# A change to a kernel

A Trainium2 kernel in raw Bass. Each change is traced through the code before it is run; then its result is given, and at the end why.

## The inputs

From the reference program:

~~~python
D_MODEL = 1024
BATCH = 1
SEQ = 1024
DEPTH = 2
CHUNK = 64
EPS = 1e-6
NEG = -1e30
N_EVEN = (DEPTH + 1) // 2
N_ODD = DEPTH // 2
SSD_HEADS = 16
SSD_HEAD_DIM = 64
SSD_INNER = SSD_HEADS * SSD_HEAD_DIM
SSD_GROUPS = 2
SSD_HPG = SSD_HEADS // SSD_GROUPS
SSD_STATE = 128
SSD_GN = SSD_GROUPS * SSD_STATE
SSD_XBC = SSD_INNER + 2 * SSD_GN
SSD_CONV = 4
ML_HEADS = 4
ML_QK_DIM = 128
ML_V_DIM = 256
ML_QK = ML_HEADS * ML_QK_DIM
ML_INNER = ML_HEADS * ML_V_DIM
ML_CONV = 4
DA_HEADS = 8
DA_QK_DIM = 64
DA_V_DIM = 2 * DA_QK_DIM
DA_QK = DA_HEADS * 2 * DA_QK_DIM
DA_INNER = DA_HEADS * DA_V_DIM
Q_BLOCK = 128
ALIBI_SLOPES = tuple(2.0 ** (-8.0 * (h + 1) / DA_HEADS) for h in range(DA_HEADS))
AB_SIZES = (SSD_INNER, SSD_XBC, SSD_HEADS, ML_INNER, ML_QK, ML_QK, ML_INNER, ML_HEADS, ML_HEADS, ML_INNER)
AB_SPLITS = tuple(int(s) for s in np.cumsum(AB_SIZES)[:-1])
AB_COLS = int(sum(AB_SIZES))
AB_OUT = SSD_INNER + ML_INNER
C_COLS = int(sum(C_SIZES))
~~~

The reference program's inputs, by name, type and shape:

~~~text
x: float32 [1, 1024, 1024]
ab_norm_g: float32 [1, 1024]
ab_w_in: float32 [1, 1024, 6680]
ab_ssd_conv_w: float32 [1, 4, 1536]
ab_ssd_conv_b: float32 [1, 1536]
ab_dt_bias: float32 [1, 16]
ab_a_log: float32 [1, 16]
ab_d_skip: float32 [1, 16]
ab_ssd_norm_g: float32 [1, 1024]
ab_ml_conv_w: float32 [1, 4, 1024]
ab_ml_conv_b: float32 [1, 1024]
ab_i_bias: float32 [1, 4]
ab_f_bias: float32 [1, 4]
ab_ml_norm_g: float32 [1, 1024]
ab_w_out: float32 [1, 2048, 1024]
c_norm_g: float32 [1, 1024]
c_w_in: float32 [1, 1024, 4096]
c_lam_q1: float32 [1, 64]
c_lam_k1: float32 [1, 64]
c_lam_q2: float32 [1, 64]
c_lam_k2: float32 [1, 64]
c_subln_g: float32 [1, 128]
c_w_out: float32 [1, 1024, 1024]
final_norm_g: float32 [1024]
~~~

## The kernel

This version passes the check below. Parts that the changes do not touch are left out, as marked.

~~~python
from contextlib import ExitStack
import numpy as np
import concourse.bass as bass
from concourse import mybir
F32 = mybir.dt.float32
F32R = mybir.dt.float32r
BF16 = mybir.dt.bfloat16
ALU = mybir.AluOpType
ACT = mybir.ActivationFunctionType
AX = mybir.AxisListType
P = 128
SEQ = 1024
D = 1024
# ... lines 14 to 72 left out
PRODUCTS = {"1": ("B11", "11"), "2": ("B21", "12"), "3": ("B22", "s4"), "4": ("T4", "22"), "5": ("T1", "s1"),
            "6": ("T2", "s2"), "7": ("T3", "s3")}
ORDER = "1267543"
FIRST = (("B11", "11"), ("B21", "12"), ("B12", "11"), ("B22", "12"), ("B11", "s1"), ("D21", "22"), ("B12", "s1"), ("T3", "22"))
SLOTS = 3
def projection_ab(nc, x, w_in, rows, feat_cols, feat_out, tok_blocks, tok_out, gate_out):
    nrows = sum(r.shape[0] for r in rows)
    nf, nt = len(feat_cols), len(tok_blocks)
    nb = nf + nt
    HB, HK = BLK // 2, KT // 2
    kinds = "".join("f" * (n < nf) + "t" * (n < nt) for n in range(max(nf, nt)))
    number = [kinds[:n].count(kinds[n]) for n in range(nb)]
    tokens_upto = [kinds[:n].count("t") for n in range(nb)]
    after = lambda n, kind: n > 0 and kinds[n - 1] == kind
    F0 = len(FIRST)
    seq = lambda n, p: F0 + 7 * (n - 1) + ORDER.index(p) if n else p
    step_at = lambda s: (0, s) if s < F0 else ((s - F0) // 7 + 1, ORDER[(s - F0) % 7])
    split_of = lambda n, p: FIRST[p][0] if n == 0 else PRODUCTS[p][0]
    STEPS = F0 + 7 * (nb - 1)
    GAPS = CONV - 1
    with ExitStack() as ctx:
# ... lines 94 to 97 left out
        w_hi = [m.sb(f"w_hi{i}", [P, HK, HB], F32R) for i in range(SLOTS)]
        w_lo = [m.sb(f"w_lo{i}", [P, HK, HB], F32R) for i in range(SLOTS)]
# ... lines 100 to 124 left out
        pair = lambda s: [(bank[2 * j], bank[2 * j + 1]) for j in (s // 2 if s < F0 else (s - F0) % 4,)][0]
# ... lines 126 to 128 left out
        operand = lambda n, o: {"B11": b11, "T1": b11, "B12": b12, "T3": b12, "B21": b21, "T2": t2, "T4": t2,
                                "D21": t2, "B22": b22[n % 2]}[o] if (n, o) != (0, "T3") else b21
        b4 = lambda t: t[:, :].rearrange("p (a b) -> p a b", a=4)
        names = """rows_in x_landed0 x_landed1 x_landed2 x_landed3 b11_in b12_in b21_in b22_in0 b22_in1 g_landed ident_ok zeroed
                   rows_T cols_ok squared mean_ok rstd_ok diag_ok x_T d_h d_sum a_hi d_low
                   a_whi l_wlo d_sumw full a_p1 a_first d_out a_out a_tap tapped conv_ok silu_ok c_stored0 c_stored1
                   g_diff g_split g_split_lo g_full g_staged g_stored0 g_stored1
                   t_stored0 t_stored1 t_stored2 t_stored3 t_stored4 t_stored5 t_stored6 t_stored7""".split()
        S = {n: m.sem(n) for n in names}
        filled = lambda n, p, b: 2 * seq(n, p) + b + 1
        outs = lambda n, e, b: 14 * (n - 1) + 2 * e + b + 1
        C11, U2, U3, C22, U4, C21, C12 = range(7)
# ... lines 141 to 144 left out
        def _(sp):
# ... lines 146 to 149 left out
            def load_b(n, j, k):
# ... lines 151 to 153 left out
                if n == 1:
                    if o == "B22":
                        sp.wait_ge(S["x_T"], 2 * TILES)
                    else:
                        sp.wait_ge(S["l_wlo"], {"B11": 4, "B12": 6, "B21": 7}[o] + 1)
                        sp.wait_ge(S["d_sumw"], 2)
                elif n:
                    if o == "B22":
                        sp.wait_ge(S["l_wlo"], (seq(n - 2, "3") if n > 2 else 7) + 1)
                    else:
                        sp.wait_ge(S["l_wlo"], seq(n - 1, {"B11": "5", "B12": "7", "B21": "2"}[o]) + 1)
                    if o == "B21":
                        sp.wait_ge(S["d_sumw"], sum_at(n - 1, "T4"))
                sp.dma_start(operand(n, o)[:, :, :], src).then_inc(S[{"B11": "b11_in", "B12": "b12_in", "B21": "b21_in",
# ... lines 168 to 171 left out
            def store_tokens(n, i, k):
                func = tok_blocks[number[n]][1]
                for b in (0, 1):
                    if func == ACT.Copy:
                        sp.wait_ge(S["d_out"], outs(n, {(0, 0): C11, (1, 1): C22, (1, 0): C21, (0, 1): C12}[i, k], b))
# ... lines 177 to 183 left out
            load_x(1)
            at = 0
            for r in rows:
                sp.dma_start(row_in[at:at + r.shape[0], :], r).then_inc(S["rows_in"], 16)
                at += r.shape[0]
            load_x(2)
            load_x(3)
            load_b(0, 0, 0)
            load_b(0, 1, 0)
            load_x(4)
            load_x(5)
            load_b(0, 0, 1)
            load_b(0, 1, 1)
            load_x(6)
            load_x(7)
            with nc.allow_non_contiguous_dma(reason="24 gate columns"):
                for c, w, o in ((C_DT, SSD_HEADS, 0), (C_IG, 2 * ML_HEADS, SSD_HEADS)):
                    sp.dma_start(g_raw[:, 0:KT, o:o + w], w_in[:, c:c + w].rearrange("(k p) n -> p k n", p=P)
                                 ).then_inc(S["g_landed"], 16)
            def store_gates(s):
                sp.wait_ge(S["g_staged"], s + 1)
                sp.dma_start(gate_out[:, s * BLK:(s + 1) * BLK], g_st[s]).then_inc(S[f"g_stored{s}"], 16)
            store_gates(0)
            for n in range(nb):
                features = (lambda f: store_feature(n - 1, f)) if after(n, "f") else (lambda f: None)
                blocks = (lambda j, k: load_b(n + 1, j, k)) if n + 1 < nb else (lambda j, k: None)
                features(0)
                blocks(1, 1)
                blocks(0, 1)
                features(1)
                blocks(0, 0)
                features(2)
                if kinds[n] == "t":
                    store_tokens(n, 0, 0)
                blocks(1, 0)
                if n == 0:
                    store_gates(1)
                features(3)
                if kinds[n] == "t":
                    for i, k in ((1, 1), (1, 0), (0, 1)):
                        store_tokens(n, i, k)
            for s in (0, 1):
                sp.wait_ge(S[f"g_stored{s}"], 16)
                sp.wait_ge(S[f"c_stored{s}"], 16 * 2 * nf)
            for r in range(8):
                sp.wait_ge(S[f"t_stored{r}"], 16 * nt)
        @block.gpsimd
        def _(gp):
            identity(gp, ident, S["ident_ok"], 2)
            gp.memset(half[:, :], -0.5).then_inc(S["zeroed"], 1)
            gp.memset(out_raw[:, :, 0:GAPS], 0.0).then_inc(S["zeroed"], 1)
            gp.wait_ge(S["zeroed"], 1)
            def scale_of(t):
                r = rstd[:, t:t + 1]
                gp.wait_ge(S["squared"], t + 1)
                gp.tensor_scalar(r, sumsq[:, t:t + 1], 1.0 / D, EPS, ALU.mult, ALU.add).then_inc(S["mean_ok"], 1)
                gp.wait_ge(S["mean_ok"], t + 1)
                gp.tensor_tensor(r, r, half[:, :], ALU.pow).then_inc(S["rstd_ok"], 1)
            def diagonal(t):
                gp.wait_ge(S["rstd_ok"], t + 1)
                if t >= 2:
                    gp.wait_ge(S["x_T"], 2 * (t - 1))
                gp.tensor_tensor(diag[t % 2][:, :], ident[:, :], rstd[:, t:t + 1].broadcast_to([P, P]), ALU.mult
                                 ).then_inc(S["diag_ok"], 1)
            def low_weights(s):
                n, p = step_at(s)
                gp.wait_ge(S["a_whi"], s + 1)
                gp.tensor_tensor(w_lo[s % SLOTS][:, :, :], operand(n, split_of(n, p))[:, :, :],
                                 w_hi[s % SLOTS][:, :, :].bitcast(F32), ALU.subtract).then_inc(S["l_wlo"], 1)
            for t in range(4):
                scale_of(t)
                diagonal(t)
            low_weights(0)
            low_weights(1)
            scale_of(4)
            diagonal(4)
            scale_of(5)
            diagonal(5)
            scale_of(6)
            scale_of(7)
# ... lines 264 to 270 stand in the diff
            def square(t):
                act.wait_ge(S[f"x_landed{t % XIN}"], 16 * (t // XIN + 1))
                if t:
                    act.wait_ge(S["squared"], t)
                nc.scalar.activation(junk[:, :], x_in[t % XIN], ACT.Square, accum_out=sumsq[:, t:t + 1]).then_inc(S["squared"], 1)
            def high_early(t):
                ts = slice(t * P, (t + 1) * P)
                for i, (a, src) in enumerate((("11", raw_11), ("12", raw_12))):
                    act.wait_ge(S["d_h"], 2 * t + i + 1)
                    nc.scalar.copy(A[a][0][:, :, ts], src[:, :, ts]).then_inc(S["a_hi"], 1)
            def high_late(t):
                u = t - 4
                ts = slice(u * P, (u + 1) * P)
                act.wait_ge(S["d_h"], 2 * t + 1)
                nc.scalar.copy(A["22"][0][:, :, ts], h_f[t % 2][:, HK:KT, :]).then_inc(S["a_hi"], 1)
                for i, (a, src) in enumerate((("s1", s1_f[t % 2][:, :, :]), ("s3", h_f[t % 2][:, 0:HK, :]),
                                              ("s2", raw_11[:, :, ts]), ("s4", raw_12[:, :, ts]))):
                    act.wait_ge(S["d_sum"], 4 * u + i + 1)
                    nc.scalar.copy(A[a][0][:, :, ts], src).then_inc(S["a_hi"], 1)
            def high_weights(s):
                n, p = step_at(s)
                o = split_of(n, p)
                if o[0] in "TD":
                    act.wait_ge(S["d_sumw"], sum_at(n, o))
                elif o == "B22":
                    act.wait_ge(S[f"b22_in{n % 2}"], 16 * (n // 2 + 1))
                else:
                    act.wait_ge(S[{"B11": "b11_in", "B12": "b12_in", "B21": "b21_in"}[o]], 16 * (n + 1))
                if s >= SLOTS:
                    act.wait_ge(S["full"], 2 * (s - SLOTS + 1))
                nc.scalar.copy(w_hi[s % SLOTS][:, :, :], operand(n, o)[:, :, :]).then_inc(S["a_whi"], 1)
            def keep_first(n):
                for b in (0, 1):
                    act.wait_ge(S["full"], filled(n, "1", b))
                    if n == 1:
                        act.wait_ge(S["x_T"], 2 * 5)
                        act.wait_ge(S["squared"], 5)
                    else:
                        act.wait_ge(S["d_out"], outs(n - 1, U4, b))
                    nc.scalar.copy(p1[:, b, :], pair(seq(n, "1"))[b][:, :]).then_inc(S["a_p1"], 1)
            def keep_block0(q):
                i, k = divmod(q, 2)
                if q == 0:
                    act.wait_ge(S["d_low"], 28)
                for b in (0, 1):
                    act.wait_ge(S["full"], filled(0, 2 * q + 1, b))
                    nc.scalar.copy(area(i, k, b), pair(2 * q)[b][:, :]).then_inc(S["a_first"], 1)
            def first_tap(n, f):
                i = 4 * number[n] + f
                if n == 0 and f == 0:
                    act.wait_ge(S["zeroed"], 2)
                    act.wait_ge(S["g_stored0"], 16)
                if n:
                    act.wait_ge(S["d_out"], outs(n, C21 if f < 2 else C12, f % 2))
                else:
                    act.wait_ge(S["a_first"], 7 + f % 2)
                act.wait_ge(S[f"c_stored{f % 2}"], 16 * (2 * number[n] + f // 2))
                nc.scalar.activation(c_acc[f % 2][:, :], out_raw[:, f, 0:SEQ], ACT.Identity, scale=cols[:, i + KT:i + KT + 1],
                                     bias=cols[:, i + KT + CONV * FEAT_T:i + KT + CONV * FEAT_T + 1]).then_inc(S["a_tap"], 1)
            def silu(n, f):
                act.wait_ge(S["conv_ok"], 4 * number[n] + f + 1)
                nc.scalar.activation(c_acc[f % 2][:, :], c_acc[f % 2][:, :], ACT.Silu).then_inc(S["silu_ok"], 1)
            def gate_of_quarter(n, i, k, e):
                func = tok_blocks[number[n]][1]
                for b in (0, 1):
                    act.wait_ge(S["d_out"], outs(n, e, b))
                    if func != ACT.Copy:
                        nc.scalar.activation(area(i, k, b), area(i, k, b), func).then_inc(S["a_out"], 1)
            def keep_gates(s):
                act.wait_ge(S["g_full"], s + 1)
                if s == 0:
                    act.wait_ge(S["x_T"], 2 * 6)
                    act.wait_ge(S["squared"], 6)
                else:
                    act.wait_ge(S["d_low"], 28)
                nc.scalar.copy(g_st[s], g_bank[s][0:GATES, :]).then_inc(S["g_staged"], 1)
            square(0)
            square(1)
            square(2)
            high_early(0)
# ... lines 351 to 374 left out
            for s in range(F0, F0 + SLOTS):
# ... lines 376 to 380 left out
            for n in range(1, nb):
                for k, p in enumerate(ORDER):
                    s = seq(n, p)
# ... lines 384 to 392 left out
                    if kinds[n] == "t" and k in (2, 5, 6):
                        gate_of_quarter(n, *{2: (0, 0, C11), 5: (1, 1, C22), 6: (1, 0, C21)}[k])
# ... lines 395 to 397 left out
                    if s + SLOTS < STEPS:
                        high_weights(s + SLOTS)
            gate_of_quarter(nb - 1, 0, 1, C12)
        @block.vector
        def _(dve):
# ... lines 403 to 416 left out
            def low_early(t):
                ts = slice(t * P, (t + 1) * P)
                for i, (a, src) in enumerate((("11", raw_11), ("12", raw_12))):
                    dve.wait_ge(S["a_hi"], 2 * t + i + 1)
                    dve.tensor_tensor(A[a][1][:, :, ts], src[:, :, ts], A[a][0][:, :, ts].bitcast(F32), ALU.subtract
                                      ).then_inc(S["d_low"], 1)
            def sums_of_tile(t):
# ... lines 424 to 427 left out
                    dve.wait_ge(S["d_low"], 8)
                dve.wait_ge(S["d_h"], 2 * t + 2)
                dve.tensor_tensor(s1_f[t % 2][:, :, :], h21, h22, ALU.add).then_inc(S["d_sum"], 1)
                dve.wait_ge(S["d_sum"], 4 * u + 1)
                dve.tensor_tensor(h21, raw_11[:, :, ts], h21, ALU.subtract).then_inc(S["d_sum"], 1)
                dve.wait_ge(S["d_sum"], 4 * u + 2)
                dve.tensor_tensor(raw_11[:, :, ts], s1_f[t % 2][:, :, :], raw_11[:, :, ts], ALU.subtract).then_inc(S["d_sum"], 1)
                dve.wait_ge(S["d_sum"], 4 * u + 3)
                dve.tensor_tensor(raw_12[:, :, ts], raw_12[:, :, ts], raw_11[:, :, ts], ALU.subtract).then_inc(S["d_sum"], 1)
            def low_late(t):
                u = t - 4
                ts = slice(u * P, (u + 1) * P)
                for i, (a, src) in enumerate((("22", h_f[t % 2][:, HK:KT, :]), ("s1", s1_f[t % 2][:, :, :]),
                                              ("s3", h_f[t % 2][:, 0:HK, :]), ("s2", raw_11[:, :, ts]),
                                              ("s4", raw_12[:, :, ts]))):
                    dve.wait_ge(S["a_hi"], 8 + 5 * u + 1 + i)
                    dve.tensor_tensor(A[a][1][:, :, ts], src, A[a][0][:, :, ts].bitcast(F32), ALU.subtract
                                      ).then_inc(S["d_low"], 1)
            def sum_weights(n, o):
                if n == 0:
                    into, x0, x1 = {"D21": (t2, b21, b11), "T3": (b21, b22[0], b12)}[o]
                else:
                    into, x0, x1 = {"T1": (b11, b12, b11), "T2": (t2, b22[n % 2], b11), "T3": (b12, b22[n % 2], b12),
                                    "T4": (t2, t2, b21)}[o]
                if o == "D21":
                    dve.wait_ge(S["b11_in"], 16)
                    dve.wait_ge(S["b21_in"], 16)
                if o == "T1":
                    dve.wait_ge(S["b12_in"], 16 * (n + 1))
                    dve.wait_ge(S["l_wlo"], seq(n, "1") + 1)
                if o == "T2":
                    dve.wait_ge(S[f"b22_in{n % 2}"], 16 * (n // 2 + 1))
                    dve.wait_ge(S["d_sumw"], sum_at(n, "T1"))
                    dve.wait_ge(S["l_wlo"], (seq(n - 1, "4") if n > 1 else 5) + 1)
                if o == "T3" and n:
                    dve.wait_ge(S["d_sumw"], sum_at(n, "T1"))
                if o == "T3" and n == 0:
                    dve.wait_ge(S["b12_in"], 16)
                    dve.wait_ge(S["b22_in0"], 16)
                    dve.wait_ge(S["d_sumw"], 1)
                    dve.wait_ge(S["l_wlo"], 2)
                if o == "T4":
                    dve.wait_ge(S["l_wlo"], seq(n, "6") + 1)
                    dve.wait_ge(S["d_sumw"], sum_at(n, "T2"))
                dve.tensor_tensor(into[:, :, :], x0[:, :, :], x1[:, :, :], ALU.subtract).then_inc(S["d_sumw"], 1)
            def quarters(n, e):
                p = "2675543"[e]
                for b in (0, 1):
                    dve.wait_ge(S["full"], filled(n, p, b))
                    if e in (C11, U2):
                        dve.wait_ge(S["a_p1"], 2 * (n - 1) + b + 1)
                    if e == U2:
                        dve.wait_ge(S["d_out"], outs(n, C11, b))
                    if e in (U3, U4, C22):
                        dve.wait_ge(S["d_out"], outs(n, U3 if e == C22 else U2, b))
                    if e in (C21, C12):
                        dve.wait_ge(S["d_out"], outs(n, C22 if e == C21 else U4, b))
                    if e in (C11, U3, C22, U4):
                        i, k = {C11: (0, 0), U3: (1, 0), C22: (1, 1), U4: (0, 1)}[e]
                        if after(n, "f"):
                            dve.wait_ge(S["conv_ok"], 4 * number[n - 1] + 2 * k + b + 1)
                        else:
                            dve.wait_ge(S[f"t_stored{area_id(i, k, b)}"], 16 * tokens_upto[n])
                    acc = pair(seq(n, p))[b][:, :]
                    src = {C11: p1[:, b, :], U2: p1[:, b, :], U3: p1[:, b, :], U4: p1[:, b, :], C22: area(1, 0, b),
                           C21: area(1, 0, b), C12: area(0, 1, b)}[e]
                    into = {C11: area(0, 0, b), U2: p1[:, b, :], U3: area(1, 0, b), C22: area(1, 1, b), U4: area(0, 1, b),
                            C21: area(1, 0, b), C12: area(0, 1, b)}[e]
                    if e == C21:
                        dve.tensor_tensor(into, src, acc, ALU.subtract).then_inc(S["d_out"], 1)
                    else:
                        dve.tensor_tensor(into, acc, src, ALU.add).then_inc(S["d_out"], 1)
            def conv(n, f):
                i = 4 * number[n] + f
                acc = c_acc[f % 2][:, :]
                raw = lambda j: out_raw[:, f, j:j + SEQ]
                dve.wait_ge(S["a_tap"], i + 1)
                for j in range(1, CONV):
                    if j > 1:
                        dve.wait_ge(S["tapped"], (CONV - 2) * i + j - 1)
# ... lines 508 to 513 stand in the diff
            gained(0)
            for t in range(1, 4):
                gained(t)
                low_early(t - 1)
            low_early(3)
            sum_weights(0, "D21")
            gained(4)
            sums_of_tile(4)
            low_late(4)
            gained(5)
            sums_of_tile(5)
            low_late(5)
            dve.wait_ge(S["g_landed"], 32)
            dve.tensor_tensor(g_raw[:, KT:, :], g_raw[:, HK:KT, :], g_raw[:, 0:HK, :], ALU.subtract).then_inc(S["g_diff"], 1)
            dve.wait_ge(S["g_diff"], 1)
            dve.tensor_copy(g_hi[:, :, :], g_raw[:, :, :]).then_inc(S["g_split"], 1)
            dve.wait_ge(S["g_split"], 1)
            dve.tensor_tensor(g_lo[:, :, :], g_raw[:, :, :], g_hi[:, :, :].bitcast(F32), ALU.subtract).then_inc(S["g_split_lo"], 1)
            gained(6)
            sums_of_tile(6)
            low_late(6)
            gained(7)
            sums_of_tile(7)
            low_late(7)
            sum_weights(0, "T3")
            sum_weights(1, "T1")
            sum_weights(1, "T2")
# ... lines 541 to 560 stand in the diff
        @block.tensor
        def _(pe):
            def transpose_tile(t):
                pe.wait_ge(S["diag_ok"], t + 1)
                if t == 1:
                    pe.wait_ge(S["cols_ok"], 1)
                if t >= 2:
                    pe.wait_ge(S["d_h"], (t - 1) * 2)
                for s in (0, 1):
                    for k in range(HK):
                        mm = pe.matmul(t_bank[t % 2][s][:, k * P:(k + 1) * P],
                                       x_in[t % XIN][:, (HK * s + k) * P:(HK * s + k + 1) * P], diag[t % 2][:, :],
                                       start=True, stop=True)
                    mm.then_inc(S["x_T"], 1)
            def product(n, p):
                s = seq(n, p)
                wh, wl = w_hi[s % SLOTS], w_lo[s % SLOTS]
                ah, al = A[FIRST[p][1] if n == 0 else PRODUCTS[p][1]]
                opens, closes = n > 0 or p % 2 == 0, n > 0 or p % 2 == 1
                pe.wait_ge(S["l_wlo"], s + 1)
                if n == 0:
                    pe.wait_ge(S["d_low"], 7 if p == 0 else 8 if p < 4 else 25)
                    if p == 6:
                        pe.wait_ge(S["g_staged"], 1)
                if n == 1 and p == "6":
                    pe.wait_ge(S["g_staged"], 2)
                if n == 1 and p in "673":
                    pe.wait_ge(S["d_low"], {"7": 26, "6": 27, "3": 28}[p])
                for b in (0, 1):
                    if F0 <= s < F0 + 4:
                        pe.wait_ge(S["a_first"], 2 * (s - F0) + b + 1)
                    if s >= F0 + 4:
                        n4, p4 = step_at(s - 4)
                        if p4 == "1":
                            pe.wait_ge(S["a_p1"], 2 * (n4 - 1) + b + 1)
                        else:
                            last_read = {"2": C11, "6": U2, "7": U3, "5": U4, "4": C21, "3": C12}[p4]
                            pe.wait_ge(S["d_out"], outs(n4, last_read, b))
                    out = pair(s)[b]
                    if kinds[n] == "f":
                        fs = slice(b * P, (b + 1) * P)
                        for k in range(HK):
                            for i, (x0, x1) in enumerate(((wh, ah), (wh, al), (wl, ah))):
                                mm = pe.matmul(out[:, :], x0[:, k, fs], x1[:, k, :], start=opens and k == 0 and i == 0,
                                               stop=closes and k == HK - 1 and i == 2)
                    else:
                        for h in (0, 1):
                            ts = slice((2 * b + h) * P, (2 * b + h + 1) * P)
                            for k in range(HK):
                                for i, (x0, x1) in enumerate(((ah, wh), (ah, wl), (al, wh))):
                                    mm = pe.matmul(out[:, h * HB:(h + 1) * HB], x0[:, k, ts], x1[:, k, :],
                                                   start=k == 0 and i == 0, stop=k == HK - 1 and i == 2)
                    mm.then_inc(S["full"], 1)
                    if n == 0 and p < 2:
                        transpose_tile(4 + 2 * p + b)
            def gates(s):
                pe.wait_ge(S["g_split_lo"], 1)
                if s == 0:
                    pe.wait_ge(S["d_h"], 2 * TILES)
                else:
                    pe.wait_ge(S["a_first"], 6)
                parts = (("11", 0), ("12", HK)) if s == 0 else (("s1", 0), ("22", KT))
                for j, (a, g) in enumerate(parts):
                    for k in range(HK):
                        for i, (x0, x1) in enumerate(((g_hi, A[a][0]), (g_hi, A[a][1]), (g_lo, A[a][0]))):
                            mm = pe.matmul(g_bank[s][0:GATES, :], x0[:, g + k, :], x1[:, k, :], start=j == 0 and k == 0 and i == 0,
                                           stop=j == 1 and k == HK - 1 and i == 2)
                mm.then_inc(S["g_full"], 1)
            transpose_tile(0)
            pe.wait_ge(S["rows_in"], 16 * len(rows))
            pe.wait_ge(S["ident_ok"], 2)
            pe.transpose(bank[3][:, 0:nrows], row_in[0:nrows, :], ident[0:nrows, 0:nrows]).then_inc(S["rows_T"], 1)
            for t in range(1, 4):
                transpose_tile(t)
            for p in range(F0):
                product(0, p)
                if p == 3:
                    gates(0)
            gates(1)
            for n in range(1, nb):
                for p in ORDER:
# ... lines 642 to 656 left out
def scan_gates(nc, keep, gate_rows, dt_bias, a_log, i_bias, f_bias, feat, tok, chunk, load_consts):
    with ExitStack() as ctx:
# ... lines 659 to 779 left out
        def _(dve):
# ... lines 781 to 818 left out
            chain(dve.tensor_tensor(table[:, :, T_U:T_U + ML_HEADS], raw[:, :, SSD_HEADS:SSD_HEADS + ML_HEADS],
                                    s[:, :, f], ALU.subtract))
# ... lines 821 to 837 left out
def scan_chunks(nc, keep, yT, feat, tok, chunk, w_out, w_ahead):
    VW = ML_V + 1
    HG = SSD_HEADS // SSD_GROUPS
    XS, BT, CT, QT, KTL = 0, 8, 10, 12, 16
# ... lines 842 to 880 left out
        S = {n: m.sem(n) for n in names}
# ... lines 882 to 1216 left out
def out_projection(nc, tag, yT, x, w_out, w_ahead, x1):
    HALF = D // 2
    QT, Q = OUT_QT, AB_OUT_T // OUT_QT
    PIECES = 2 * Q
    with ExitStack() as ctx:
# ... lines 1222 to 1226 left out
        w_hi = [m.sb(f"w_hi{i}", [P, QT, HALF], F32R) for i in (0, 1)]
        w_lo = [m.sb(f"w_lo{i}", [P, QT, HALF], F32R) for i in (0, 1)]
        xr = m.sb("xr", [P, TILES, HALF])
        ps = m.ps("ps", [P, 8, 512])
        S = {n: m.sem(n) for n in "a_yhi a_whi d_ylo d_wlo p_part d_x1 x_landed x1_stored".split()}
# ... lines 1232 to 1257 left out
        def _(act):
            for i in range(PIECES):
                if i >= 2:
                    act.wait_ge(S["p_part"], TILES * (i - 1))
                for c in (2 * i, 2 * i + 1):
                    nc.scalar.copy(half(y_hi[i % 2], c), whole(c)).then_inc(S["a_yhi"], 1)
                    if c % 2 == 0:
                        act.wait_ge(w_landed[i % 2], 16 * (i // 2 + 1))
                        nc.scalar.copy(w_hi[i % 2][:, :, :], w_raw[i % 2][:, :, :]).then_inc(S["a_whi"], 1)
        @block.vector
        def _(dve):
# ... lines 1269 to 1273 left out
            for i in range(PIECES):
                if i == Q + 1:
                    residual(0)
                for c in (2 * i, 2 * i + 1):
                    dve.wait_ge(S["a_yhi"], c + 1)
                    dve.tensor_tensor(half(y_lo[i % 2], c), whole(c), half(y_hi[i % 2], c).bitcast(F32),
                                      ALU.subtract).then_inc(S["d_ylo"], 1)
                    if c % 2 == 0:
                        dve.wait_ge(S["a_whi"], i + 1)
                        dve.tensor_tensor(w_lo[i % 2][:, :, :], w_raw[i % 2][:, :, :], w_hi[i % 2][:, :, :].bitcast(F32),
                                          ALU.subtract).then_inc(S["d_wlo"], 1)
            residual(1)
        @block.tensor
        def _(pe):
            for i in range(PIECES):
                j, q = divmod(i, Q)
                pe.wait_ge(S["d_wlo"], i + 1)
                wl, wh = w_lo[i % 2], w_hi[i % 2]
# ... lines 1292 to 1302 left out
UNITS_RING = 6
W_RAW = 2
def layer2(nc, x1, norm_g, w_in, lams, subln_g, w_out, final_g, yt_dram, z_dram, out):
# ... lines 1306 to 1360 left out
    with ExitStack() as ctx:
# ... lines 1362 to 1366 left out
        w_hi = m.sb("w_hi", [P, UNITS_RING, D], F32R)
        w_lo = m.sb("w_lo", [P, UNITS_RING, D], F32R)
# ... lines 1369 to 1413 left out
        names = """rows_in x_landed0 x_landed1 x_landed2 x_landed3 w_landed0 w_landed1 const_in pool_ok iota_ok dist_ok
                   rows_T cols_ok squared mean_ok rstd_ok diag_ok normed x_T hf_ok hhi_ok h_ok
                   w_high l_wlo full a_fe d_fe lam_sum lam_exp lam_ok
# ... lines 1417 to 1419 left out
        S = {n: m.sem(n) for n in names}
# ... lines 1421 to 1427 left out
        def _(sp):
# ... lines 1429 to 1432 left out
            def load_unit(u):
                kind, i = units[u]
                if u >= W_RAW:
                    sp.wait_ge(S["l_wlo"], u - W_RAW + 1)
# ... lines 1437 to 1511 left out
            sp.wait_ge(S["l_wlo"], len(units) - 1)
# ... lines 1513 to 1518 left out
        def _(gp):
            def low_unit(u):
                w = u % UNITS_RING
                gp.wait_ge(S["w_high"], u + 1)
                gp.tensor_tensor(w_lo[:, w, :], w_raw[u % W_RAW][:, :], w_hi[:, w, :].bitcast(F32),
                                 ALU.subtract).then_inc(S["l_wlo"], 1)
# ... lines 1525 to 1576 left out
        def _(act):
# ... lines 1578 to 1592 left out
            def high_unit(u, after=None):
# ... lines 1594 to 1599 left out
                nc.scalar.copy(w_hi[:, u % UNITS_RING, :], w_raw[u % W_RAW][:, :]).then_inc(S["w_high"], 1)
# ... lines 1601 to 1693 left out
        def _(dve):
# ... lines 1695 to 1701 left out
            def low(t):
                ts = slice(t * P, (t + 1) * P)
                for s in (0, 1):
                    dve.wait_ge(S["hhi_ok"], t * 2 + (s + 1))
                    dve.tensor_tensor(h_lo[:, 4 * s:4 * s + 4, ts], h_f[t % 2][s],
                                      h_hi[:, 4 * s:4 * s + 4, ts].bitcast(F32), ALU.subtract).then_inc(S["h_ok"], 1)
            def keep_low(g):
# ... lines 1709 to 1713 left out
                if kind == "q":
                    e = dve.scalar_tensor_tensor(out=q_lo[a % 2][:, c], in0=ps[:, bank_of(g), :], scalar=SCALE / SLOPES[a],
                                                 in1=q_hi[a % 2][:, c].bitcast(F32), op0=ALU.mult, op1=ALU.subtract)
                else:
                    e = dve.tensor_tensor(k_lo[a % 2][:, c], ps[:, bank_of(g), :], k_hi[a % 2][:, c].bitcast(F32),
                                          ALU.subtract)
                e.then_inc(S["d_fe"], 1)
            def high_unit(u):
# ... lines 1722 to 1724 left out
                dve.tensor_copy(w_hi[:, u % UNITS_RING, :], w_raw[u % W_RAW][:, :]).then_inc(S["w_high"], 1)
# ... lines 1726 to 1767 left out
            def gate_low(h):
                dve.wait_ge(S["a_yghi"], h + 1)
                dve.tensor_tensor(h_lo[:, h, :], yg[h % 2], h_hi[:, h, :].bitcast(F32), ALU.subtract).then_inc(S["d_yglo"], 1)
# ... lines 1771 to 1792 left out
            dve.tensor_tensor(neg_lam[:, :], lam2[:, 1:2], lam2[:, 0:1], ALU.subtract).then_inc(S["lam_ok"], 1)
# ... lines 1794 to 1853 left out
        def _(pe):
# ... lines 1855 to 1867 left out
            def step(i):
# ... lines 1869 to 1871 left out
                if k == 0:
                    pe.wait_ge(S["l_wlo"], max(units_in(g)) + 1)
# ... lines 1874 to 1882 left out
                if kind == "v":
                    u = units_in(g)[0] % UNITS_RING
                    ts, ks = slice(b * P, (b + 1) * P), slice(k * P, (k + 1) * P)
                    pairs = ((h_hi[:, k, ts], w_hi[:, u:u + 4, ks]), (h_hi[:, k, ts], w_lo[:, u:u + 4, ks]),
                             (h_lo[:, k, ts], w_hi[:, u:u + 4, ks]))
                    o = o.rearrange("p (f c) -> p f c", c=P)
                else:
                    u, ts = units_in(g)[0], slice(b * BLK, (b + 1) * BLK)
                    wh, wl = proj_w(w_hi, u)[:, k, :], proj_w(w_lo, u)[:, k, :]
# ... lines 1892 to 1970 left out
            def out_step(j, t, k):
                u = U_PROJ + 4 * j + k // 2
                wh, wl = out_w(w_hi, u)[:, k % 2, :], out_w(w_lo, u)[:, k % 2, :]
# ... lines 1974 to 1979 left out
            for k in range(KT - 1):
                pe.wait_ge(S["d_yglo"], k + 1)
                pe.wait_ge(S["l_wlo"], U_PROJ + k // 2 + 1)
# ... lines 1983 to 1996 left out
            pe.wait_ge(S["l_wlo"], len(units))
# ... lines 1998 to 2067 left out
~~~

## The check

Each version is built for the chip and then run in the instruction-level simulator with its race detector on. The run must end, and the outputs must be finite and agree with the reference within bounds. A version can fail by a data race, a semaphore race, a deadlock, NaN or inf, wrong values, a read of memory that it has not written, or a refusal by the build. The simulator fills memory that was never written with NaN and refuses most reads of bytes that still belong to an earlier tile.

## Change 1, to the kernel above

~~~diff
--- before.py
+++ after.py
@@ -264,7 +264,7 @@
             diagonal(6)
             low_weights(2)
             diagonal(7)
-            for s in range(3, STEPS):
+            for s in range(3, F0 + 2):
                 low_weights(s)
         @block.scalar
         def _(act):
@@ -508,6 +508,15 @@
                     c = i + KT + j * FEAT_T
                     dve.scalar_tensor_tensor(out=acc, in0=raw(j), scalar=cols[:, c:c + 1], in1=acc, op0=ALU.mult, op1=ALU.add
                                              ).then_inc(S["tapped" if j < CONV - 1 else "conv_ok"], 1)
+            def low_weights(s):
+                if s >= STEPS:
+                    return
+                n, p = step_at(s)
+                dve.wait_ge(S["a_whi"], s + 1)
+                if s == F0 + 2:
+                    dve.wait_ge(S["l_wlo"], F0 + 2)
+                dve.tensor_tensor(w_lo[s % SLOTS][:, :, :], operand(n, split_of(n, p))[:, :, :],
+                                  w_hi[s % SLOTS][:, :, :].bitcast(F32), ALU.subtract).then_inc(S["l_wlo"], 1)
             dve.wait_ge(S["rows_T"], 1)
             dve.tensor_copy(cols[:, :], bank[3][:, 0:nrows]).then_inc(S["cols_ok"], 1)
             dve.wait_ge(S["cols_ok"], 1)
@@ -541,20 +550,27 @@
             sum_weights(1, "T3")
             for n in range(1, nb):
                 turned = (lambda f: conv(n - 1, f)) if after(n, "f") else (lambda f: None)
+                low_weights(seq(n, "1") + 2)
                 turned(0)
                 turned(1)
+                low_weights(seq(n, "2") + 2)
                 quarters(n, C11)
                 turned(2)
+                low_weights(seq(n, "6") + 2)
                 quarters(n, U2)
                 sum_weights(n, "T4")
                 turned(3)
+                low_weights(seq(n, "7") + 2)
                 quarters(n, U3)
                 if n + 1 < nb:
                     sum_weights(n + 1, "T1")
                     sum_weights(n + 1, "T2")
+                low_weights(seq(n, "5") + 2)
                 quarters(n, C22)
                 quarters(n, U4)
+                low_weights(seq(n, "4") + 2)
                 quarters(n, C21)
+                low_weights(seq(n, "3") + 2)
                 if n + 1 < nb:
                     sum_weights(n + 1, "T3")
                 quarters(n, C12)
~~~

### Trace

1. The diff hunk by hunk.
- Hunk 1: the GpSimd loop `for s in range(3, STEPS)` becomes `range(3, F0 + 2)`. It touches `w_lo[s % SLOTS]`, `w_hi`, `a_whi` and `l_wlo`.
- Hunk 2: a new `low_weights(s)` on VectorE, returning for `s >= STEPS`. It waits on `a_whi`, waits once on `l_wlo` at `s == F0 + 2`, and increments `l_wlo`.
- Hunk 3: seven calls per block `n`, at `seq(n, p) + 2` for each `p`, placed between `turned`, `quarters` and `sum_weights`.

2. Numbers. `FIRST` has eight entries, so F0 = 8. `ORDER = "1267543"` gives, for n = 1: "1" at 8, "2" at 9, "6" at 10, "7" at 11, "5" at 12, "4" at 13, "3" at 14. For n = 2, "1" is 15 and "3" is 21. GpSimd covers s = 0..9. The VectorE calls for n = 1 are 10, 11, 12, 13, 14, 15, 16 and for n = 2 they are 17..23. Is any step missed or doubled? Consecutive blocks are seven apart, so the sequence is contiguous, and in the last block the two calls at STEPS and STEPS + 1 return early. Every step is produced once.

3. Is `l_wlo` raced by its two producers? GpSimd's last increment brings it to 10. VectorE holds at `if s == F0 + 2: dve.wait_ge(S["l_wlo"], F0 + 2)`, that is l_wlo >= 10, before it can add the eleventh. Later increments come from one engine, whose queue is strict FIFO. The value s + 1 still means that step s is written; that wait closes the question.

4. Are the operands legal? `w_lo`, `w_hi` and the `operand` tiles are used as SBUF tiles; VectorE already subtracts a bitcast F32R tile from an F32 tile in `low_early`. Shape [P, HK, HB] is the same on all three. All lie in SBUF and none in PSUM.

5. Is the slot free when VectorE writes it? For s = 10 the slot is 1, last used by step 7. `high_weights(10)` waits `full >= 2 * (10 - 3 + 1)` = 16, which PE reaches after product step 7, and VectorE waits `a_whi >= 11`. So the matmul reads of `w_lo[1]` precede the write. For s = 13 the wait is full >= 22, covering step 10, also slot 1. The same `a_whi` chain covers the landed or summed operand, since `high_weights` waits on `b.._in` or `d_sumw` first.

6. Walk VectorE from the block of first sums. `sum_weights(1, "T1")` waits `l_wlo >= seq(1, "1") + 1` = 9. That is GpSimd's step 8, still produced there. `sum_weights(1, "T2")` waits l_wlo >= 6, and `sum_weights(1, "T3")` waits only on `d_sumw`. None depends on a step that moved.

7. Enter n = 1. `low_weights(10)` takes `l_wlo` to 11. It needs `high_weights(10)`, which the ScalarE loop `range(F0, F0 + SLOTS)` covers as far as its printed head shows; the body is left out. `low_weights(11)` takes it to 12. `quarters(1, C11)` waits `filled(1, "2", b)`, at most 20, meaning PE step 9, which needs l_wlo >= 10. Then `low_weights(12)` gives 13, and `quarters(1, U2)` waits for step 10 (l_wlo >= 11). Both are already met by then.

8. `sum_weights(1, "T4")` waits `l_wlo >= seq(1, "6") + 1` = 11, satisfied by step 10 earlier on the same queue. Then `low_weights(13)`, whose split is T4, follows the T4 sum, so ScalarE's `sum_at(1, "T4")` wait can be met. It takes `l_wlo` to 14. `quarters(1, U3)` waits for `full` of step 11, which needs l_wlo >= 12. Available.

9. The next lines are `if n + 1 < nb: sum_weights(n + 1, "T1")`. Inside, for n = 2: `dve.wait_ge(S["b12_in"], 48)` and `dve.wait_ge(S["l_wlo"], seq(n, "1") + 1)`, that is l_wlo >= 16. What is the count? VectorE has issued steps 10, 11, 12 and 13 only, so it is at most 14. Who supplies 15 and 16? Steps 14 and 15, now `low_weights(seq(1, "5") + 2)` and `low_weights(seq(1, "4") + 2)`. Both stand after this wait on the same VectorE queue.

10. Could another engine raise it? GpSimd ends at s = 9 after `range(3, F0 + 2)`, and the printed increments of `l_wlo` in this function are only those two. The Trainium skill's page "PSUM — Partial Sum Buffer" states that the VectorE queue is strict FIFO, so a later instruction cannot pass the blocked wait. VectorE therefore stays there with the count at 14. Previously GpSimd ran ahead independently and could supply step 15 once PE had finished step 12, so the old wait was reachable.

11. Is n = 2 real? The input widths give 1024 + 1536 + 1024 + 512 + 512 + 1024 + 1024 columns beside the gates and the last 1024. The code also tests `if n > 2` in `load_b`, and gate columns are separate. Feature blocks and token blocks together far exceed two 512-column blocks, so nb > 2 and the branch is taken at the first trip of the loop.

12. What follows elsewhere? PE `product(1, "3")`, step 14, waits l_wlo >= 15 and never gets it; ScalarE's later `high_weights` waits on `full` then stop, and SP's loads of the following blocks wait on `l_wlo` too. No clear of the semaphore intervenes.

13. Remaining places. In the last block the `sum_weights(n + 1, ...)` calls are skipped, so the cycle would not appear there, but the first trip stops before it. The T2 wait for n = 2, `seq(1, "4") + 1` = 14, is met by step 13 and would pass if reached. Left-out ScalarE lines could not supply steps 14 and 15 of `w_lo` for this wait.

14. Weighing. Slot reuse, the semaphore handover and the operands hold on the printed lines. The certain fault is VectorE waiting for l_wlo >= 16 ahead of its own two increments that would reach it. It arises on every schedule, at block n = 1, before any output could be compared. The forecast is a hang.

Verdict before the run: it deadlocks (chance of passing: 2 in 100).

### Result

The version deadlocked.

~~~text
DeadlockException: Deadlock detected!
simulate(): machine quiescent with 8 timeline(s) still parked — deadlock:
  Core 0: DVE waits for an instruction of its own.
  The program has branches, so an instruction said to be still to come may never run.
  Core 0: DVE is stuck at I-1340 (TensorTensor, kernel.py:472): p_l_wlo (Sem125) is 14 and must be >= 16. DVE I-1346 (TensorTensor, kernel.py:518) would add 1, but comes 3 instructions after this wait, on the same engine; 77 more instructions would add to it.
  Core 0: SP is stuck at I-118 (DMACopy, kernel.py:181): p_a_out (Sem131) is 2 and must be >= 3. ACT I-644 (Activation, kernel.py:338) would add 1, but ACT is stuck at it; 45 more instructions would add to it.
  Core 0: PL is stuck at I-6297 (EventSemaphore, just before kernel.py:93): barrier_Pool_Activation_PE_DVE_SP_gather (Sem96) is 0 and must be >= 4. SP I-6294 (Drain) would add 1, but comes 135 instructions after I-118, where SP is stuck; 47 more instructions would add to it.
  Core 0: PE is stuck at I-2978 (EventSemaphore, just before kernel.py:627): p_l_wlo (Sem125) is 14 and must be >= 15. DVE I-1346 (TensorTensor, kernel.py:518) would add 1, but comes 3 instructions after I-1340, where DVE is stuck; 77 more instructions would add to it.
  Core 0: ACT is stuck at I-644 (Activation, kernel.py:338): p_d_out (Sem130) is 6 and must be >= 7. DVE I-1350 (TensorTensor, kernel.py:499) would add 1, but comes 5 instructions after I-1340, where DVE is stuck; 161 more i
~~~

## Trying a fix

Step 9 of the trace found it: DVE at line 472 is `sum_weights(2, "T1")`, needing `l_wlo` 16 with 14 present. Its own `low_weights(14)` and `low_weights(15)` must precede it. Moving the T1 and T2 sums below both keeps the `d_sumw` order.

~~~diff
--- before.py
+++ after.py
@@ -563,11 +563,11 @@
                 low_weights(seq(n, "7") + 2)
                 quarters(n, U3)
-                if n + 1 < nb:
-                    sum_weights(n + 1, "T1")
-                    sum_weights(n + 1, "T2")
                 low_weights(seq(n, "5") + 2)
                 quarters(n, C22)
                 quarters(n, U4)
                 low_weights(seq(n, "4") + 2)
+                if n + 1 < nb:
+                    sum_weights(n + 1, "T1")
+                    sum_weights(n + 1, "T2")
                 quarters(n, C21)
                 low_weights(seq(n, "3") + 2)
~~~

`low_weights(seq(n, "4") + 2)` brings `l_wlo` to `seq(n + 1, "1") + 1`, exactly what the T1 sum awaits. The sums still precede T3 and the first step that splits T2, `seq(n + 1, "6")`. `quarters(n, C22)` and `quarters(n, U4)` need step 12 of block 1, which uses no later sum. The remaining risk is the order of the left-out ScalarE lines in later blocks, against which the earlier low-weight calls could form another cycle. Chance of passing: 86 in 100.

The patched version passed the check.

The run confirms the new order: the two waits on `l_wlo` in the T1 and T2 sums, one in each, can be met in every block, and the left-out ScalarE lines close no other cycle. The patched version was not run on a chip. The patch cures the fault and keeps the low weights from step 10 on VectorE. It gives up starting the next block's T1 and T2 sums before `quarters(n, C22)` and `quarters(n, U4)`.

## Why change 1 failed

The deciding rule: a wait that only later instructions of its own in-order queue can meet never ends. The code gives the order and the Trainium skill's PSUM page gives VectorE's strict FIFO. Before the change, GpSimd's separate queue, `range(3, STEPS)`, supplied the increments while VectorE stood at the wait. A chip would hang too by that rule; not run.

The trace in hindsight. The trace's forecast was right. Step 9 decided it, with step 10 excluding GpSimd.

Step 11 is false in "beside the gates and the last 1024": its seven widths already include the last 1024 and sum to 6656, thirteen blocks of 512. The message fits nb = 13: steps 14 to 91 are 78 increments, I-1346 plus 77.

Step 12 is false in "ScalarE's later `high_weights` waits on `full` then stop": ACT is stuck on `p_d_out`, 6 of 7, which is `outs(1, C22, 0)` in `gate_of_quarter`. SP is stuck on `p_a_out`, not in a load on `l_wlo`. PE's >= 15 was right.

Steps 7 and 13 rested partly on left-out ScalarE lines. The patched version bears out the handover and slot claims of steps 3 and 5 in the simulator.

To carry over. When the producer of a semaphore moves onto an engine that also waits on it, compute the threshold of each such wait and check that every increment which this engine must supply for it stands before it on that in-order queue, and that the increments left to other engines do not depend on a later instruction of that queue.
